# A change to a kernel

A Trainium2 kernel in Tile. Each change is traced through the code before it is run; then its result is given, and at the end why.

## The inputs

From the reference program:

~~~python
D_MODEL = 2048
BATCH = 1
SEQ = 512
DEPTH = 2
DEC_BATCH = 8
DEC_SEQ = 8
PAST_LEN = 4096
PAGE_SIZE = 128
N_META = 16
N_EVEN = (DEPTH + 1) // 2
N_ODD = DEPTH // 2
MIX_W = D_MODEL // 2
W_A = MIX_W
CONV_W = 31
S5_WIDTH = MIX_W
S5_GROUP = 16
S5_GROUPS = S5_WIDTH // S5_GROUP
S5_STATE = 64
W_C = MIX_W
M_HEADS = 4
M_DK = W_C // M_HEADS
M_DV = W_C // M_HEADS
M_CHUNK = 64
W_D = MIX_W
R_K = 64
R_HEADS = W_D // R_K
R_DECAY_LORA = 64
R_A_LORA = 64
R_SHIFT_SIZES = (W_D, W_D, W_D, R_DECAY_LORA, R_A_LORA)
R_SHIFT_COLS = sum(R_SHIFT_SIZES)
EVEN_SIZES = (W_A, W_A, W_A, S5_WIDTH, S5_WIDTH)
EVEN_IN = sum(EVEN_SIZES)
ODD_SIZES = (W_C, W_C, W_C, W_C, M_HEADS, M_HEADS, W_C, R_SHIFT_COLS, W_D)
ODD_IN = sum(ODD_SIZES)
LN_EPS = 1e-5
R_LN_EPS = 64e-5
ALPHA = (2 * DEPTH) ** 0.25
BETA = (8 * DEPTH) ** -0.25
kernel_name = 'hybrid_conv_s5_mlstm_rwkv7_step'
_first_inputs = setup_inputs
_narrow_inputs = setup_inputs
~~~

## The kernel

This version passes the check below. Parts that the changes do not touch are left out, as marked.

~~~python
import math
from collections import deque
from contextlib import ExitStack, contextmanager
import numpy as np
import concourse.bacc as bacc
import concourse.bass as bass
import concourse.tile as tile
from concourse import bass_utils, mybir
F32 = mybir.dt.float32
F32R = mybir.dt.float32r
I32 = mybir.dt.int32
AF = mybir.ActivationFunctionType
OP = mybir.AluOpType
# ... lines 14 to 16 left out
NT = 592
# ... lines 18 to 25 left out
def _consts():
    p = np.arange(128)
# ... lines 28 to 30 left out
    c["bones"] = (p[:, None] // 64 == p[None, :] // 64)
    c["eye16"] = (p[:, None] % 16 == np.arange(16)[None, :])
    s = p % 64
    t = np.arange(64)
    lt, le = s[:, None] < t[None, :], s[:, None] <= t[None, :]
    same = s[:, None] // 8 == t[None, :] // 8
    c["gmask"] = np.concatenate([lt, le], 1)
    c["smask"] = np.concatenate([lt & same, le & same], 1)
    c["n0"] = (p[:, None] % 16 == np.arange(16)[None, :])
    c["blk"] = (p[:, None] // 16 == np.arange(8)[None, :])
    c["off"] = c["bones"] & (s[:, None] // 16 < (p % 64)[None, :] // 16)
    c["blk4"] = (s[:, None] // 16 == np.arange(4)[None, :])
    c["sq8"] = (s[:, None] // 8 == np.arange(8)[None, :])
    c["cmat"] = np.eye(128) - c["bones"] / 64.0
    c["dmask"] = 200.0 * (p[:, None] > p[None, :])
    tok = 464 + p
    tcol = 512 + np.arange(80)
# ... lines 48 to 54 left out
    c["rreset"] = np.broadcast_to(reset, (128, 128))
# ... lines 56 to 62 left out
    for h in range(4):
        s4[h, h] = 1
    c["sel4"] = s4.reshape(128, 512)
    term = p % 32 // 8
    low = np.stack([term == 1, term == 2], 1).astype(np.float32)
    c["low"], c["sign"] = low, 1 - 2 * low
    base = ("ident", "ones", "bones", "eye16")
    rw = ("gmask", "smask", "n0", "blk", "blk4", "off", "sq8", "cmat", "rreset")
    f = lambda ks: _pack([(k, np.asarray(c[k], np.float32)) for k in ks])
    return f(base), f(rw), f([k for k in c if k not in base + rw])
def _stripes(w):
    k, n = w.shape
    return np.ascontiguousarray(w.reshape(k // 128, 128, n // 128, 128).transpose(2, 1, 0, 3))
def _cols(v):
    return v.reshape(-1, 128).T
def _gp(v):
    v = v.reshape((32, 2, 64) + v.shape[2:])
    v = np.moveaxis(v, 0, 2)
    return v.reshape((128, 32) + v.shape[3:])
def _pack(parts):
    at, out, n = {}, [], 0
    for k, v in parts:
        v = v.reshape(v.shape[0], -1)
        if v.shape[0] < 128:
            v = np.concatenate([v, np.zeros((128 - v.shape[0], v.shape[1]), np.float32)], 0)
        at[k] = (n, n + v.shape[1])
        n += v.shape[1]
        out.append(v)
    return np.ascontiguousarray(np.concatenate(out, 1)), at
def layout(x):
    x = {k: np.asarray(v) for k, v in x.items()}
# ... lines 94 to 96 left out
    (a["cst"], ca), (a["cst1"], ca1), (a["cst2"], ca2) = _consts()
    a["par0"], p0 = _pack([
        ("convw", x["a_conv_w"][0].T.reshape(8, 128, 31).transpose(1, 0, 2)),
        ("convb", _cols(x["a_conv_b"][0])),
        ("alng", _cols(x["a_ln_g"][0])),
        ("alnb", _cols(x["a_ln_b"][0])),
        ("glub", _cols(x["s5_glu_b"][0])),
        ("lng", _cols(x["ev_ln_g"][0])),
        ("lnb", _cols(x["ev_ln_b"][0])),
    ])
    a["par5"], p5 = _pack([
# ... lines 108 to 112 left out
    a["s5b"] = np.ascontiguousarray(np.stack([
        _gp(x["s5_b_re"][0]), _gp(x["s5_b_im"][0]),
        _gp(x["s5_c_re"][0].transpose(0, 2, 1)), _gp(x["s5_c_im"][0].transpose(0, 2, 1))]))
    a["s5x0"] = np.ascontiguousarray(np.stack(
        [_gp(x[k][0].transpose(1, 2, 0)) for k in ("state_ssm_re", "state_ssm_im")], 1))
    a["par1"], p1 = _pack([
        ("hng", _cols(x["m_hn_g"][0])),
        ("mu", _cols(x["r_mu"][0])),
        ("w0", _cols(x["r_w0"][0])),
        ("a0", _cols(x["r_a0"][0])),
        ("kk", _cols(x["r_kk"][0])),
        ("ka", _cols(x["r_ka"][0])),
        ("rk", _cols(x["r_rk"][0].reshape(-1))),
        ("rlng", _cols(x["r_ln_g"][0])),
        ("rlnb", _cols(x["r_ln_b"][0])),
        ("lng", _cols(x["od_ln_g"][0])),
        ("lnb", _cols(x["od_ln_b"][0])),
        ("shift", x["state_rwkv_shift"][0].T.reshape(25, 128, 8).transpose(1, 0, 2)),
        ("igb", x["m_ig_b"][0][:, None]),
        ("fgb", x["m_fg_b"][0][:, None]),
        ("m0", x["state_mlstm_m"][0].T),
        ("n0", x["state_mlstm_n"][0].reshape(8, 4, 2, 128).transpose(3, 1, 2, 0)),
    ])
    a["w2a2"] = np.ascontiguousarray(np.stack([np.concatenate([x[k][0]] * 2, 0) for k in ("r_w2", "r_a2")], 1))
# ... lines 137 to 147 left out
    a["w_m"] = _stripes(np.concatenate([w[:, 0:4096], w[:, 4104:5128]], 1))
    wg = np.zeros((2048, 128), np.float32)
    wg[:, 0:4], wg[:, 32:36] = w[:, 4096:4100], w[:, 4100:4104]
    a["w_g"] = _stripes(wg)
    a["w_r"] = _stripes(w[:, 5128:9352])
    a["w_oo"] = _stripes(x["od_w_out"][0])
    return a, dict(c=ca, c1=ca1, c2=ca2, p0=p0, p5=p5, p1=p1)
OUTS = {
    "yT": (2048, 576),
    "o_conv": (1024, 9, 30),
    "o_ssm": (128, 2, 32, 9),
    "o_mc": (9, 4, 128, 2, 256),
    "o_mn": (4, 128, 2, 9),
# ... lines 161 to 183 left out
        return lambda out, *a, **kw: (self, fn, out, a, kw)
AP = bass.AP
def delay(p, e):
# ... lines 187 to 194 stand in the diff
        if fn == "transpose":
            return 0.12
        return n / 2400 + 0.003 if ins[0].dtype == F32R else max(n / 600 + 0.01, 0.11 + n / 1050)
    n = max([n] + [math.prod(z.shape[1:]) for z in ins])
    cols = sum(z.shape[1:] == (1,) for z in ins) * (n > 1)
# ... lines 200 to 209 left out
class Weave:
    def __init__(self, K, banks):
        nc = K.nc
        self.K, self.free = K, dict(banks)
        self.T, self.V, self.A, self.G, self.D = (Engine(*z) for z in (
            ("T", nc.tensor), ("V", nc.vector), ("A", nc.scalar), ("G", nc.gpsimd), ("D", nc.sync)))
        self.now = dict.fromkeys("TVAGD", 0.0)
# ... lines 217 to 221 left out
    def ready(self, op):
# ... lines 223 to 225 left out
        for z in ins + [out]:
            f, p = self.done.get(z.name, (0.0, e))
            t = max(t, f + delay(p, e))
        for p, f in self.used.get(out.name, {}).items():
            t = max(t, f + (delay(p, e) if p != e else 0.0))
        if out.name not in self.done and out.space != DRAM:
# ... lines 232 to 234 left out
            if len(ring) >= n:
                for p, f in self.used.get(ring[-n], {}).items():
                    t = max(t, f + (delay(p, e) if p != e else 0.0))
        return t, ins
    def emit(self, op, start, ins):
        eng, fn, out, a, kw = op
        e = eng.name
        if e == "D":
            self.now[e] = start + 0.06
            n = math.prod(out.shape) * 4
# ... lines 245 to 259 left out
    def run(self, threads):
        ths = [[p, g, None, None] for p, g in sorted(threads, key=lambda z: z[0])]
        while ths:
            moved = False
            for th in list(ths):
                while th[2] is None or th[2][0] != "op":
                    if th[2] is None:
                        value = None
                    elif th[2][0] == "if":
                        if not th[2][1]():
                            break
                        value = None
                    else:
                        tag = th[2][1]
# ... lines 274 to 278 left out
                    try:
                        y = th[1].send(value)
                    except StopIteration:
                        ths.remove(th)
# ... lines 283 to 285 left out
                    if callable(y):
                        th[2] = ("if", y)
                    elif isinstance(y, str):
                        th[2] = ("get", y)
                    else:
                        th[2] = ("op", y) + self.ready(y)
            ops = [th for th in ths if th[2][0] == "op"]
            if not ops:
                assert moved or not ths, "no thread can go on"
                continue
# ... lines 296 to 302 stand in the diff
def straight(K, gen):
    value = None
    while True:
        try:
# ... lines 307 to 315 left out
def both(*gens):
    out = {}
    while len(out) < len(gens):
        for i, g in enumerate(gens):
# ... lines 320 to 325 left out
class Lazy(dict):
# ... lines 327 to 337 left out
def setup(nc, tc, es, I, at):
    K = Ctx()
    K.nc, K.tc, K.I, K.at = nc, tc, I, at
    K.cp = es.enter_context(tc.tile_pool(name="cp", bufs=1))
    K.ps = es.enter_context(tc.tile_pool(name="ps", bufs=4, space=PSUM))
    K.dr = es.enter_context(tc.tile_pool(name="dr", bufs=1, space=DRAM))
    K.wp = es.enter_context(tc.tile_pool(name="wp", bufs=4))
    K.xp = es.enter_context(tc.tile_pool(name="xp", bufs=16))
    K.cst = cst = K.cp.tile([128, I["cst"].shape[1]], F32, name="cst")
    K.c = {k: cst[:, a:b] for k, (a, b) in at["c"].items()}
# ... lines 348 to 350 left out
    with K.tc.tile_pool(name="sp", bufs=3, reuse_waits="tile") as K.sp:
        yield
def bc(ap, shape):
    return ap.to_broadcast(shape)
def split(K, x, H, L, e=None):
    K.nc.scalar.copy(H, x)
    (e or K.nc.vector).tensor_tensor(L, x, H.bitcast(F32), op=OP.subtract)
# ... lines 358 to 361 left out
def resident(K, pool, W, s):
    out = {}
    for k0 in korder(16)[::4]:
        raw = K.wp.tile([128, 4, 128], F32, name="wraw", bufs=3)
        K.nc.sync.dma_start(raw, W[s, :, k0:k0 + 4, :])
        H, L = (pool.tile([128, 4, 128], F32R, name=m, bufs=14) for m in ("w3h", "w3l"))
        split(K, raw, H, L)
        for i in range(4):
            out[k0 + i] = H[:, i], L[:, i]
    return out
def dense_s(K, ws, rhs, span):
    a, b = span
    out = [accs(K, [span])[0] for _ in ws]
    for i, k in enumerate(korder(16)):
        H, L = rhs[k]
        for o, w in zip(out, ws):
            wh, wl = w[k]
            for ww, x, st, sp in ((wh, H, i == 0, False), (wh, L, False, False), (wl, H, False, i == 15)):
                K.nc.tensor.matmul(o, ww, x[:, a:b], start=st, stop=sp)
    return out
def dense(K, W, s, nk, rhs, spans):
    return run(dense_g(K, W, s, nk, rhs, spans))
def dense_g(K, W, s, nk, rhs, spans):
# ... lines 385 to 387 left out
    for i0 in range(0, nk, n):
        k0 = order[i0]
        raw = K.wp.tile([128, n, 128], F32, name="wraw", bufs=3)
        nc.sync.dma_start(raw, W[s, :, k0:k0 + n, :])
        wh, wl = (K.wp.tile([128, n, 128], F32R, name=m, bufs=2) for m in ("wh", "wl"))
        split(K, raw, wh, wl, nc.vector)
        for kk in range(n):
            k, i = k0 + kk, i0 + kk
            H, L = rhs[k]
# ... lines 397 to 402 left out
def side(K, tag="sps"):
    return K.ss.tile([128, 512], F32, name=tag, bufs=K.banks[tag])
@contextmanager
def banks(K, **n):
    K.banks = n
    with K.tc.tile_pool(name="ss", bufs=1, space=PSUM, reuse_waits="tile") as K.ss:
# ... lines 409 to 411 left out
        self.K, self.n, self.spans = K, n, spans
# ... lines 413 to 436 left out
        nc, V, f = self.K.nc, self.K.nc.vector, 1.0 / (128 * self.n)
# ... lines 438 to 440 left out
        V.scalar_tensor_tensor(v, q, f, t, op0=OP.mult, op1=OP.subtract)
        nc.scalar.activation(v, v, AF.Sqrt, bias=self.eps)
        V.tensor_scalar(c, p, f, None, op0=OP.mult)
        V.reciprocal(v, v)
        return c, v
def exp_acc(K, pool, x, shape, tag=None, bufs=1):
# ... lines 447 to 450 left out
    V = nc.vector
    V.tensor_scalar(x, x, -87.0, 88.0, op0=OP.max, op1=OP.min)
    V.tensor_scalar(n, x, math.log2(math.e), 12582912.0, op0=OP.mult, op1=OP.add)
    V.tensor_scalar(n, n, 12582912.0, None, op0=OP.subtract)
# ... lines 455 to 459 left out
    V.tensor_scalar(e, n, 127.0, 8388608.0, op0=OP.add, op1=OP.mult)
    V.scalar_tensor_tensor(x, x, 1.0, e.bitcast(F32), op0=OP.add, op1=OP.mult)
def s5_setup(K, pool):
    nc, V = K.nc, K.nc.vector
    S = Ctx()
    sh = [128, 32]
    T = lambda name, shape=sh: pool.tile(shape, F32, name="s5" + name, bufs=1)
    A = lambda name, shape: pool.tile(shape, F32, name="s5" + name, tag="s5a", bufs=4)
    tt = lambda o, a, b, op: V.tensor_tensor(o, a, b, op=op)
    par = T("par", [128, K.I["par5"].shape[1]])
    nc.sync.dma_start(par, K.I["par5"])
    P = {k: par[:, a:b] for k, (a, b) in K.at["p5"].items()}
    dt, mag, th = T("dt"), T("mag"), T("th")
# ... lines 473 to 479 left out
    V.tensor_scalar(n, n, 12582912.0, None, op0=OP.subtract)
    c1 = 6.28125
    c2 = float(np.float32(np.round((2 * math.pi - c1) * 2 ** 20) / 2 ** 20))
# ... lines 483 to 521 left out
    V.tensor_scalar(am, ar, 1.0, None, op0=OP.subtract)
# ... lines 523 to 561 left out
    nc, G = K.nc, K.nc.gpsimd
# ... lines 563 to 568 left out
    G.tensor_tensor(w0, rr, br, op=OP.mult)
    G.tensor_tensor(t, ri, bi, op=OP.mult)
    G.tensor_tensor(w0, w0, t, op=OP.subtract)
    G.tensor_tensor(w1, rr, bi, op=OP.mult)
    G.tensor_tensor(t, ri, br, op=OP.mult)
    G.tensor_tensor(w1, w1, t, op=OP.add)
# ... lines 575 to 590 left out
    nc, G = K.nc, K.nc.gpsimd
# ... lines 592 to 610 left out
def s5_tables(K, pool, S, j):
    nc, G = K.nc, K.nc.gpsimd
    gs = slice(4 * j, 4 * j + 4)
    sh = [128, 4, 9, 16]
    ca0, ca1, t = (pool.tile(sh, F32, name="s5t" + k, tag="s5a", bufs=4) for k in "abc")
    cr, ci = (bc(z[:, gs, None, :], sh) for z in (S.cr, S.ci))
    pr, pi, npi = (bc(z[:, gs, :, None], sh) for z in (S.pr, S.pi, S.npi))
    G.tensor_tensor(ca0, cr, pr, op=OP.mult)
    G.tensor_tensor(t, ci, pi, op=OP.mult)
    G.tensor_tensor(ca0, ca0, t, op=OP.subtract)
    G.tensor_tensor(ca1, cr, npi, op=OP.mult)
    G.tensor_tensor(t, ci, pr, op=OP.mult)
    G.tensor_tensor(ca1, ca1, t, op=OP.subtract)
# ... lines 624 to 630 left out
        for r, ca in enumerate((ca0, ca1)):
# ... lines 632 to 636 left out
    G.tensor_tensor(dm, bc(K.c["eye16"][:32, None, :], [32, 4, 16]), bc(S.dd[:32, gs, None], [32, 4, 16]), op=OP.mult)
# ... lines 638 to 647 left out
def s5_out(K, pool, S, j, ub, yb):
    nc = K.nc
    gl = slice(4 * (j % 4), 4 * (j % 4) + 4)
    ca, m1 = s5_tables(K, pool, S, j)
# ... lines 652 to 682 left out
def silu2(K, pool, acc, spans, name, nt=NT, bufs=3):
    nc = K.nc
    off = spans[0][0]
# ... lines 686 to 691 left out
def spill(K, dst, m, nt=NT):
# ... lines 693 to 695 left out
def operand(K, x):
    H, L = (K.xp.tile([128, NT], F32R, name=n)[:, :x.shape[1]] for n in ("xh", "xl"))
    split(K, x, H, L)
    return H, L
def reload(K, src, nt=NT):
# ... lines 701 to 707 left out
    nc, V, I, spans = K.nc, K.nc.vector, K.I, SPAN0
# ... lines 709 to 734 left out
def layer0(K, O):
    nc, tc, I = K.nc, K.tc, K.I
    V = nc.vector
    spans = SPAN0
    pool = lambda name, bufs=1: tc.tile_pool(name=name, bufs=bufs, reuse_waits="tile")
    with pool("l0") as p0, stage(K), banks(K, sps=4):
        X = Lazy(lambda k: reload(K, [I["xT"][k]])[0])
        first = both(*[dense_g(K, I["w_e"], 24 + j, 16, X, spans) for j in range(2)])
        nc.sync.dma_start(K.cst, I["cst"])
        par = p0.tile([128, I["par0"].shape[1]], F32, name="par0")
        nc.sync.dma_start(par, I["par0"])
        P = {k: par[:, a:b] for k, (a, b) in K.at["p0"].items()}
        with pool("ln0") as pl, pool("cc", 8) as pc, pool("zs", 2) as pz:
            N = ColNorm(K, pl, 8, spans)
# ... lines 749 to 787 left out
            with pool("cb", 32) as cb, pool("p2", 2) as p2:
# ... lines 789 to 793 left out
                for j in range(8):
# ... lines 795 to 800 left out
                    H, L = pair()
# ... lines 802 to 808 left out
                for j in range(8):
                    sz = gate(ZA[j])
                    H, L = mix()
# ... lines 812 to 816 left out
                for j in range(8):
# ... lines 818 to 820 left out
                    H, L = pair()
# ... lines 822 to 828 left out
                for j in range(8):
# ... lines 830 to 834 left out
                    t = p2.tile([128, NT], F32, name="ct")
# ... lines 836 to 838 left out
                    H, L = mix()
                    V.tensor_tensor(sz, sz, t, op=OP.mult)
                    split(K, sz, H, L)
                    M.append((H, L))
        K.lnb0 = K.cp.tile([128, 16], F32, name="lnb0")
# ... lines 844 to 846 left out
def out_proj(K, W, M, res, P, spans, y=None, nxt=None, bias=None):
    nc, V, G, A = K.nc, K.nc.vector, K.nc.gpsimd, K.nc.scalar
# ... lines 849 to 851 left out
    with K.tc.tile_pool(name="op", bufs=1, reuse_waits="tile") as po:
        N = ColNorm(K, po, 16, spans)
        R, XS = [], []
        def add(j, acc, sp, e=None):
            r, sl = R[j], cols(sp)
            V.tensor_tensor(r[:, sl], XS[j][:, sl], acc, op=OP.add)
            if e:
                N.add(j, r, sl, e)
        for j in range(16):
            xs = po.tile([128, nt], F32, name="xs", bufs=3)
            nc.sync.dma_start(xs, res[j][:, s0:])
            if bias is not None:
                V.tensor_scalar(xs, xs, bias[:, j:j + 1], ALPHA, op0=OP.add, op1=OP.mult)
                if j > 0:
                    G.tensor_tensor(xs, xs, N.c, op=OP.subtract)
            elif j > 0:
                V.scalar_tensor_tensor(xs, xs, ALPHA, N.c, op0=OP.mult, op1=OP.subtract)
# ... lines 869 to 873 left out
            if j < 13:
                for p, sp in zip(dense(K, W, j, 16, M, spans), spans):
                    add(j, p, sp)
                if j == 0:
                    N.shift(r)
                    G.tensor_tensor(r, r, N.c, op=OP.subtract)
                N.add(j, r)
        ws = [resident(K, po, W, j) for j in (13, 14, 15)]
# ... lines 882 to 884 left out
        def norm(i):
            sl = cols(spans[i])
            mean, rstd = N.finish(i)
            for n, j in enumerate(korder(16)):
                r, g = R[j][:, sl], P["lng"][:, j:j + 1]
                G.tensor_tensor(r, r, mean, op=OP.subtract)
# ... lines 891 to 895 left out
        def operands(i):
            sl = cols(spans[i])
            for j in korder(16):
                if j not in X1:
                    X1[j] = [K.xp.tile([128, NT], F32R, name=n) for n in ("xh", "xl")]
                H, L = (z[:, sl] for z in X1[j])
                r, b = R[j][:, sl], P["lnb"][:, j:j + 1]
                A.activation(H, r, AF.Identity, bias=b)
                V.scalar_tensor_tensor(L, r, b, H.bitcast(F32), op0=OP.add, op1=OP.subtract)
# ... lines 905 to 916 left out
        for j in korder(16):
            XD[j] = K.dr.tile([128, NT], F32, name="xd", bufs=16)
            A.dma_start(XD[j], R[j])
# ... lines 920 to 926 stand in the diff
    def __init__(self, W, s, spans, then):
        self.W, self.s, self.spans, self.then = W, s, spans, then
def dense_threads(K, w, jobs, X):
    q = Ctx()
    q.raw, q.w, q.acc, q.nraw, q.nw = deque(), deque(), deque(), 0, 0
    order = korder(16)
    def loads():
        for job in jobs:
# ... lines 935 to 937 left out
            for i0 in range(0, 16, 4):
                yield lambda: q.nraw < 3
                q.nraw += 1
                raw = K.wp.tile([128, 4, 128], F32, name="wraw", bufs=3)
                yield w.D.dma_start(raw, job.W[job.s, :, order[i0]:order[i0] + 4, :])
                q.raw.append((raw, job, i0))
        q.raw.append(None)
    def splits():
        while True:
            yield lambda: q.raw and (q.nw < 2 or q.raw[0] is None)
            item = q.raw.popleft()
# ... lines 949 to 951 left out
            raw, job, i0 = item
            q.nw += 1
            wh, wl = (K.wp.tile([128, 4, 128], F32R, name=m, bufs=2) for m in ("wh", "wl"))
            yield w.A.copy(wh, raw)
            yield w.V.tensor_tensor(wl, raw, wh.bitcast(F32), op=OP.subtract)
            q.nraw -= 1
            q.w.append((wh, wl, job, i0))
    def products():
        while True:
# ... lines 961 to 965 left out
            wh, wl, job, i0 = item
# ... lines 967 to 970 left out
            for kk in range(4):
                i = i0 + kk
                H, L = X[order[i]]
                for ww, x, st, sp in ((wh, H, i == 0, False), (wh, L, False, False), (wl, H, False, i == 15)):
# ... lines 975 to 979 left out
    def results():
        while True:
# ... lines 982 to 985 left out
            yield from item[0].then(item[1])
    return q, loads(), splits(), products(), results()
def shift_mix(K, w, pool, P, i, acc, sh, out):
    V, A, G = w.V, w.A, w.G
    x = pool.tile([128, NC], F32, name="rx", bufs=1)
    d = pool.tile([128, NC], F32, name="rd", bufs=6)
    yield A.copy(x[:, 0:16], acc[0][:, 0:16])
    yield A.copy(x[:, 64:344], acc[0][:, 16:296])
    yield A.copy(x[:, 344:640], acc[1])
# ... lines 995 to 997 left out
    yield A.activation(d, x, AF.Copy, scale=P["mu1"][:, i:i + 1])
# ... lines 999 to 1001 left out
        yield V.scalar_tensor_tensor(o, prev, mu, o, op0=OP.mult, op1=OP.add)
    yield G.memset(d[:, 16:17], 0.0)
    yield G.tensor_copy(sh[:, i, :], x[:, 575::8])
    out.append(d)
def rwkv_setup(K, pool, P):
    nc, G = K.nc, K.nc.gpsimd
    R = Ctx()
    R.hw0, R.ha0 = pool.tile([128, 8], F32, name="rhw0", bufs=1), pool.tile([128, 8], F32, name="rha0", bufs=1)
    nc.vector.tensor_scalar(R.hw0, P["w0"], 0.5, None, op0=OP.mult)
    nc.vector.tensor_scalar(R.ha0, P["a0"], 0.5, None, op0=OP.mult)
    z = lambda name, shape: pool.tile(shape, F32, name=name, bufs=1)
# ... lines 1013 to 1021 stand in the diff
    W = 320
# ... lines 1023 to 1031 stand in the diff
    j1 = slice(j, j + 1)
    Q = R.q[2 * j + g] = Ctx()
    kk, q, sg, a = hp("kk"), hp("q"), hp("sg"), hp("a")
    yield V.tensor_scalar(kk, k, P["kk"][:, j1], None, op0=OP.mult)
    yield A.square(q, kk)
    for i, (o, hb) in enumerate(((sg, R.hw0), (a, R.ha0))):
        p, rows = (yield "sps")[:, :W], HALVES[i]
        yield T.matmul(p, R.wh[:, i], R.LA[:, i, cs_], start=True, stop=False)
        yield T.matmul(p, R.wl[rows, i], R.LA[rows, i, cs_], start=False, stop=True)
# ... lines 1041 to 1048 stand in the diff
    for i in range(2):
        z = q[:, 160 * i:160 * i + 160]
        yield V.reciprocal(z, z)
    yield tt(V, kk, kk, q, OP.mult)
# ... lines 1053 to 1055 left out
    for ch in range(5):
        m = c["rreset"][:, 64:128] if (g == 1 and ch == 4) else c["rreset"][:, 0:64]
        sl = slice(64 * ch, 64 * ch + 64)
        yield V.tensor_tensor_scan(cum[:, sl], m, sg[:, sl], 0.0, op0=OP.mult, op1=OP.add)
    yield tt(V, sg, cum, sg, OP.subtract)
    yield A.activation(sg, sg, AF.Exp, scale=-ED)
    dec = hp("dec")
    yield A.activation(dec, cum, AF.Exp, scale=-ED)
    yield A.activation(cum, cum, AF.Exp, scale=ED)
    Q.dend = pool.tile([128, 13], F32, name="rdend", bufs=4)
    yield G.tensor_copy(Q.dend[:, 0:5], dec[:, 63::64])
    if g == 1:
        yield G.tensor_copy(Q.dend[:, 5:13], dec[:, 263::8])
    yield tt(V, sg, kk, sg, OP.mult)
    yield tt(G, dec, r, dec, OP.mult)
    yield tt(V, kk, kk, a, OP.mult)
# ... lines 1072 to 1078 stand in the diff
    Q.z = kk, q, sg, a, cum, dec
def rwkv_back(K, w, pool, P, R, j, g):
    T, V, A, G, c = w.T, w.V, w.A, w.G, K.c1
    W = 320
    tt = lambda e, o, a, b, op: e.tensor_tensor(o, a, b, op=op)
    hp = lambda name: pool.tile([128, W], F32, name="rh", bufs=8)
    c5 = lambda z: z.rearrange("p (c t) -> p c t", t=64)
    Q = R.q[2 * j + g]
    kk, q, sg, a, cum, dec = Q.z
    Q.AR = AR = pool.tile([128, 5, 2, 64], F32, name="rar", bufs=2)
    yield A.copy(AR[:, :, 0], c5(sg))
    yield A.copy(AR[:, :, 1], c5(dec))
    for s in HALVES:
        yield tt(V, R.B[s, :, s], c5(kk[s]), c5(cum[s]), OP.mult)
    for s in HALVES:
        yield tt(V, R.Kh[s, :, s], c5(a[s]), c5(cum[s]), OP.mult)
    for s in HALVES:
        yield A.copy(R.V[s, :, s], c5(Q.bon[s]))
    R.nfront += 1
    Q.gm = gm = pool.tile([128, 5, 2, 128], F32, name="rgm", bufs=2)
    for c0 in (0, 2, 4):
        n = min(2, 5 - c0)
        p = yield "sps"
        for ch in range(c0, c0 + n):
            for i, src in enumerate((R.B, R.Kh)):
                yield T.matmul(p[:, 256 * (ch - c0) + 128 * i:256 * (ch - c0) + 128 * i + 128], src[:, ch],
                               AR[:, ch].rearrange("p a t -> p (a t)"), start=True, stop=True)
        m = c["smask"] if (g == 1 and c0 == 4) else c["gmask"]
        x = 2 * n
        yield tt(V, gm[:, c0:c0 + n].rearrange("p c i x -> p (c i) x"),
                 p[:, :128 * x].rearrange("p (c x) -> p c x", x=128), bc(m[:, None, :], [128, x, 128]), OP.mult)
        w.give("sps")
    Q.U = U = gm[:, :, 0, 0:64]
    dg4, dg = hp("dg4"), pool.tile([128, 5, 16], F32, name="rdg", bufs=1)
    b4 = lambda z: z.rearrange("p c (b t) -> p c b t", t=16)
    yield tt(V, b4(c5(dg4)), b4(U), bc(c["blk4"][:, None, :, None], [128, 5, 4, 16]), OP.mult)
    yield V.tensor_reduce(dg, c5(dg4).rearrange("p c (b t) -> p c t b", t=16), axis=AX.X, op=OP.add)
    Q.masked = True
    cd = K.dr.tile([8, 1280], F32, name="rcd", bufs=2)
    yield w.D.dma_start(cd.rearrange("b (r x) -> (b r) x", r=16), dg.rearrange("p c t -> p (c t)"))
    cf = pool.tile([128, 16, 5, 16], F32, name="rcf", bufs=1)
# ... lines 1120 to 1127 stand in the diff
        t = pool.tile([128, 5, 16], F32, name="rnt", bufs=1)[:, :, :n]
        yield tt(G, t, cf[:, 0:n, :, n].rearrange("p s c -> p c s"), bc(N[:, :, n:n + 1], [128, 5, n]), OP.mult)
        yield tt(G, N[:, :, 0:n], N[:, :, 0:n], t, OP.subtract)
    Q.N = N
def rwkv_inverse(K, w, pool, P, R, j, g):
    T, V, A, G, c = w.T, w.V, w.A, w.G, K.c1
    Q = R.q[2 * j + g]
    U, gm = Q.U, Q.gm
    tt = lambda e, o, a, b, op: e.tensor_tensor(o, a, b, op=op)
    lv = lambda name: pool.tile([128, 4, 128], F32, name="rlv", bufs=NLV)
# ... lines 1138 to 1141 left out
    c4 = lambda p: p.rearrange("p (c x) -> p c x", c=4)
    E, m16, mx = lv("e"), lv("m16"), one("rmx")
    for s in HALVES:
# ... lines 1145 to 1156 stand in the diff
        w.give("sps")
        tok.append(t)
    R.ntoks += 1
    yield lambda: hasattr(Q, "N")
    for ch in range(5):
        o = mx if ch == x else m16[:, ch - c0]
        yield tt(G, o.rearrange("p (b t) -> p b t", t=16), bc(Q.N[:, ch, None, :], [128, 8, 16]),
                 bc(c["blk"][:, :, None], [128, 8, 16]), OP.mult)
    def prod(lhs, rhs):
        p = yield "sps"
# ... lines 1167 to 1169 left out
    H, Gt = R.H[(2 * j + g) % 2], pool.tile([128, 5, 64], F32, name="rgt_", bufs=2)
    Q.H, Q.G = H, Gt
    rhs = gm[:, :, 0]
    ZT, X0 = lv("zt"), lv("x0")
    p = yield from prod(E, m16)
    yield A.copy(flat(ZT), p)
    w.give("sps")
    p = yield from prod(m16, rhs[:, four])
    yield A.copy(flat(X0), p)
    w.give("sps")
    p = (yield "sps")[:, :128]
    yield T.matmul(p, mx, rhs[:, x], start=True, stop=True)
    for s in HALVES:
        yield V.tensor_copy(H[s, x, s], p[s, 0:64])
    yield A.copy(Gt[:, x], p[:, 64:128])
    w.give("sps")
    X = X0
    for i in range(2):
        Y = lv("x")
        p = yield from prod(ZT, X)
        yield tt(V, flat(Y), flat(X0), p, OP.subtract)
        w.give("sps")
        X = Y
    p = c4((yield from prod(ZT, X)))
    for s in HALVES:
        yield tt(V, H[s, four, s], X0[s, :, 0:64], p[s, :, 0:64], OP.subtract)
    yield tt(V, Gt[:, four], X0[:, :, 64:128], p[:, :, 64:128], OP.subtract)
    w.give("sps")
    Q.ready = True
def rwkv_chain(K, w, pool, P, R, j, g):
    T, V, A = w.T, w.V, w.A
    Q = R.q[2 * j + g]
    small = lambda name: pool.tile([128, 128], F32, name=name, bufs=2)
    if g == 0:
        R.S = None
    AR, gm, dend = Q.AR, Q.gm, Q.dend
    for ch in range(5 - g):
        meta = g == 0 and ch == 0
        S = R.S
        Kt, Vt = (Q.tok[ch][:, i] for i in range(2))
# ... lines 1210 to 1215 left out
        for s in HALVES:
# ... lines 1217 to 1226 left out
        yield T.matmul(p, Kt, Vt, start=True, stop=False)
        yield T.matmul(p, Q.H[:, ch], q, start=False, stop=True)
        R.S = S1 = small("rs")
# ... lines 1230 to 1234 left out
        if g == 1 and ch == 3:
            for s in HALVES:
                yield w.D.dma_start(K.O["o_rs"][j, s, 0, :], S1[s, s])
        if not meta:
            yield T.matmul(qy[:, 64:128], q, Q.G[:, ch], start=False, stop=True, skip_group_check=True)
            yield A.copy(Q.Y[:, 64 * ch:64 * ch + 64], qy[:, 64:128])
        w.give("qy")
        R.ntok -= 1
    R.chained += 1
def rwkv_samples(K, w, pool, P, R, j):
    T, V, A, G, c = w.T, w.V, w.A, w.G, K.c1
    Q = R.q[2 * j + 1]
    tt = lambda o, a, b, op: V.tensor_tensor(o, a, b, op=op)
    small = lambda name: pool.tile([128, 128], F32, name=name, bufs=1)
    Kt, Vt = (Q.tok[4][:, i] for i in range(2))
    AR, gm = Q.AR, Q.gm
    def spread(x):
        xm = pool.tile([128, 8, 64], F32, name="rxm", bufs=1)
        for s in HALVES:
            yield tt(xm[s], bc(x[s, None, s], [64, 8, 64]), bc(c["sq8"][s, :, None], [64, 8, 64]), OP.mult)
# ... lines 1255 to 1257 left out
    yield w.D.dma_start(sc, K.I["rs0"][j])
# ... lines 1259 to 1261 left out
    for i in range(2):
        for s in HALVES:
            yield G.tensor_copy(sb[s, :, s], sc[s, 4 * i:4 * i + 4])
        p = (yield "sps")[:, :64]
# ... lines 1266 to 1268 left out
        yield A.copy(qs[:, :, 4 * i:4 * i + 4], p.rearrange("p (b a t) -> p a b t", b=4, a=2))
        w.give("sps")
    qsf = qs.rearrange("p a b t -> p a (b t)")
    y = Q.Y[:, 256:320]
    QT = R.QT[2]
    p = (yield "sps")[:, :128]
    yield T.matmul(p, Vt, gm[:, 4, 1], start=True, stop=True)
    for s in HALVES:
        yield tt(QT[s, s], p[s, 0:64], qsf[s, 0], OP.add)
    yield tt(y, p[:, 64:128], qsf[:, 1], OP.add)
    w.give("sps")
    xm = yield from spread(Vt)
    p = (yield "sps")[:, :128]
# ... lines 1282 to 1284 left out
    w.give("sps")
    p = yield "sps"
    yield T.matmul(p, Kt, xm, start=True, stop=True)
    yield tt(scf, scf, p, OP.add)
    w.give("sps")
    p = (yield "sps")[:, :64]
    yield T.matmul(p, q, Q.G[:, 4], start=True, stop=True)
    yield tt(y, y, p, OP.add)
    w.give("sps")
    xm = yield from spread(q)
    p = yield "sps"
    yield T.matmul(p, Q.H[:, 4], xm, start=True, stop=True)
    yield tt(scf, scf, p, OP.add)
    w.give("sps")
    yield tt(sc, sc, bc(Q.dend[:, 5:13, None], [128, 8, 64]), OP.mult)
    yield w.D.dma_start(K.O["o_rs"][j, :, 1:9, :], sc)
    R.ntok -= 1
    R.sampled += 1
def rwkv_norm(K, w, pool, P, R, j, g, dst):
    T, V, A = w.T, w.V, w.A
    j1 = slice(j, j + 1)
# ... lines 1306 to 1319 stand in the diff
    for i in range(2):
        z = sq[:, n // 2 * i:n // 2 * i + n // 2]
        yield V.reciprocal(z, z)
    yield V.scalar_tensor_tensor(y, y, P["rlng"][:, j1], sq, op0=OP.mult, op1=OP.mult)
    yield V.scalar_tensor_tensor(y, y, P["rlnb"][:, j1], Q.bon[:, sl], op0=OP.add, op1=OP.add)
    yield w.D.dma_start(dst[:, 256 * g:256 * g + n], y)
def silu2_w(w, t, acc, spans):
    off = spans[0][0]
    for p, (a, b) in zip(acc, spans):
        sl = slice(a - off, b - off)
# ... lines 1330 to 1332 left out
def out_gate(K, w, pool, j, OG):
# ... lines 1334 to 1338 left out
    def prod(acc):
        yield from silu2_w(w, sz, acc, SPAN1)
        yield w.V.scalar_tensor_tensor(og, og, 1.0, sz, op0=OP.add, op1=OP.mult)
        d = K.dr.tile([128, 576], F32, name="mx", bufs=24)
        yield w.D.dma_start(d, og)
        OG.append(d)
    return [Job(K.I["w_m"], 24 + j, SPAN1, gate), Job(K.I["w_m"], 32 + j, SPAN1, prod)]
def rwkv_gate(K, w, pool, j, YR, MR):
    def prod(acc):
        y, sz = (pool.tile([128, 576], F32, name="rgt", bufs=2) for _ in range(2))
        yield w.D.dma_start(y, YR[j])
        yield from silu2_w(w, sz, acc, SPAN1)
        yield w.V.scalar_tensor_tensor(sz, sz, 0.5, y, op0=OP.mult, op1=OP.mult)
        d = K.dr.tile([128, 576], F32, name="mx", bufs=24)
        yield w.D.dma_start(d, sz)
        MR.append(d)
    return Job(K.I["w_r"], 25 + j, SPAN1, prod)
def rwkv_gate_g(K, pool, X, j, YR):
    y = pool.tile([128, 576], F32, name="rgt", bufs=4)
    K.nc.sync.dma_start(y, YR[j])
    sz = silu2(K, pool, (yield from dense_g(K, K.I["w_r"], 25 + j, 16, X, SPAN1)), SPAN1, "rgt", 576, 4)
    K.nc.vector.scalar_tensor_tensor(sz, sz, 0.5, y, op0=OP.mult, op1=OP.mult)
    return sz
def rwkv(K, P, X, YR, OG, MR, first):
    nc, tc, I = K.nc, K.tc, K.I
    E = mybir.EngineType
    side_banks = dict(sps=2, qy=1, cp=1)
    with tc.tile_pool(name="rw", bufs=1, reuse_waits="tile") as pool, banks(K, **side_banks), \
            tc.manual_schedule(engines=MANUAL):
        cst = pool.tile([128, I["cst1"].shape[1]], F32, name="cst1")
        nc.sync.dma_start(cst, I["cst1"])
        K.c1 = {k: cst[:, a:b] for k, (a, b) in K.at["c1"].items()}
        R = rwkv_setup(K, pool, P)
        sh = pool.tile([128, 25, 9], F32, name="rsh")
        R.LA = pool.tile([128, 2, NC], F32R, name="rla")
        R.rkv, R.q = {}, {}
        R.mixed, R.ntok, R.ntoks, R.chained, R.sampled, R.normed, R.nfront = 0, 0, 0, 0, 0, 0, 0
        w = Weave(K, dict(side_banks, acc=0))
        def lora(acc):
            l = []
            yield from shift_mix(K, w, pool, P, 24, acc, sh, l)
            l = l[0]
            yield w.A.activation(l[0:64], l[0:64], AF.Tanh)
            for i, s in enumerate(HALVES):
                yield w.A.copy(R.LA[s, i], l[s])
                yield w.V.tensor_tensor(R.LA[HALVES[1 - i], i], l[s], R.LA[s, i].bitcast(F32), op=OP.subtract)
        def mixed(i, j):
            return lambda acc: shift_mix(K, w, pool, P, 8 * i + j, acc, sh, R.rkv.setdefault(j, []))
        def jobs():
# ... lines 1388 to 1390 left out
            for j in range(8):
                for i in range(3):
                    if i == j == 0:
                        continue
                    while R.mixed > 5:
                        if n < 8:
                            yield from out_gate(K, w, pool, n, OG)
# ... lines 1398 to 1405 left out
            for j in range(n, 8):
                yield from out_gate(K, w, pool, j, OG)
# ... lines 1408 to 1412 left out
        def fronts():
            for n, (j, g) in enumerate(groups):
                yield lambda: len(R.rkv.get(j, [])) == 3 and R.nfront >= n and R.normed >= n - 3
                yield from rwkv_front(K, w, pool, P, R, j, g)
        def backs():
            for n, (j, g) in enumerate(groups):
                yield lambda: n in R.q and hasattr(R.q[n], "z") and R.chained >= n - 1 and R.sampled >= (n - 1) // 2 \
                    and R.ntoks >= n
                yield from rwkv_back(K, w, pool, P, R, j, g)
        def inverses():
            for n, (j, g) in enumerate(groups):
                yield lambda: n in R.q and hasattr(R.q[n], "masked")
                yield from rwkv_inverse(K, w, pool, P, R, j, g)
        def chains():
            for n, (j, g) in enumerate(groups):
                yield lambda: n in R.q and hasattr(R.q[n], "ready") and R.normed >= n - 1
                R.q[n].Y = pool.tile([128, 320], F32, name="ry", bufs=2)
                yield from rwkv_chain(K, w, pool, P, R, j, g)
        def samples():
            for j in range(8):
                n = 2 * j + 1
                yield lambda: n in R.q and hasattr(R.q[n], "Y")
                yield from rwkv_samples(K, w, pool, P, R, j)
        def norms():
            for n, (j, g) in enumerate(groups):
# ... lines 1438 to 1440 left out
                yield from rwkv_norm(K, w, pool, P, R, j, g, YR[-1])
# ... lines 1442 to 1448 left out
def parts(K, pool, x, i):
    v = x[:, NP + 32 * i:NP + 32 * i + 32].rearrange("p (s t) -> p s t", t=8)
    o = pool.tile([128, 128], F32, name="mpa", bufs=4)[:x.shape[0]]
    sh = [x.shape[0], 4, 4, 8]
    K.nc.gpsimd.tensor_copy(o.rearrange("p (s q t) -> p s q t", q=4, t=8), bc(v[:, :, None, :], sh))
    return o
def mlstm_gates(K, pool, P, X):
    nc, V, A, T, c = K.nc, K.nc.vector, K.nc.scalar, K.nc.tensor, K.c2
    g = Ctx()
    row = lambda name, tag="mt": pool.tile([4, NT], F32, name=name, tag=tag, bufs=9 if tag == "mt" else 1)
    tt = lambda o, a, b, op: V.tensor_tensor(o, a, b, op=op)
# ... lines 1460 to 1468 left out
    V.tensor_scalar(u, e, 2.0, None, op0=OP.add)
# ... lines 1470 to 1476 left out
    V.scalar_tensor_tensor(s, s, 1.0, e, op0=OP.add, op1=OP.mult)
    V.tensor_scalar(s, s, -2.0, None, op0=OP.mult)
    V.scalar_tensor_tensor(fx, fx, 0.0, s, op0=OP.min, op1=OP.add)
# ... lines 1480 to 1504 left out
        for i, t0 in enumerate((0, 128, 256, 384, 464)):
# ... lines 1506 to 1515 left out
def mlstm_head(K, pool, P, g, h, X, og, nst):
    nc, V, A, T, G, c = K.nc, K.nc.vector, K.nc.scalar, K.nc.tensor, K.nc.gpsimd, K.c2
    tt = lambda e, o, a, b, op: e.tensor_tensor(o, a, b, op=op)
# ... lines 1519 to 1545 left out
    for i, t0 in enumerate((0, 128, 256, 384, 464)):
# ... lines 1547 to 1565 left out
    for i, (s0, o0, n) in enumerate(TB + ((464, 496, 80),)):
# ... lines 1567 to 1572 left out
        V.scalar_tensor_tensor(t[:, :dn], cmb[:, o0:o0 + dn], av, mask, op0=OP.subtract, op1=OP.max)
# ... lines 1574 to 1579 left out
    n0 = P["n0"].rearrange("p (h b s) -> p h b s", h=4, b=2)[:, h]
    for b in range(2):
        tt(V, qi[:, b], qT[b][:, 512:576], inb, OP.mult)
        tt(V, qn[:, b].rearrange("p (s t) -> p s t", t=8), qi[:, b].rearrange("p (s t) -> p s t", t=8),
           bc(n0[:, b, :, None], [128, 8, 8]), OP.mult)
# ... lines 1585 to 1597 left out
    for b in range(2):
        A.copy(co[:, b], pc[b][:, 0:256])
        V.tensor_copy(nst[:, h, b, 0:1], pc[b][:, 256:257])
    nc.sync.dma_start(K.O["o_mc"][0, h], co)
    for s in range(8):
# ... lines 1603 to 1609 left out
        rows = slice(32 * (s % 4), 32 * (s % 4) + 24)
        for b in range(2):
            p = side(K)[:, :258]
            T.matmul(p, kS[rows, s // 4, 128 * b:128 * b + 128], vS[rows, s // 4], start=True, stop=True)
            V.scalar_tensor_tensor(c0[:, b], c0[:, b], deb[:, s:s + 1], p[:, 0:256], op0=OP.mult, op1=OP.add)
            V.scalar_tensor_tensor(nst[:, h, b, 1 + s:2 + s], n0[:, b, s:s + 1], deb[:, s:s + 1], p[:, 256:257],
# ... lines 1616 to 1619 left out
    for x in range(3):
        p = side(K)
        for i, (s0, o0, n) in enumerate(TB):
# ... lines 1623 to 1626 left out
        if x < 2:
            A.copy(hs[x][:, 0:512], p)
            A.copy(hs[x][:, 512:576], pB[:, 64 * x:64 * x + 64])
# ... lines 1630 to 1633 left out
    A.activation(dn, dn, AF.Square, scale=LN_EPS ** 0.5)
    sq = [big("sq") for _ in range(2)]
    for i in range(2):
# ... lines 1637 to 1640 left out
        for x in range(2):
            V.scalar_tensor_tensor(hs[x][:, sl], p, -1.0 / 256, hs[x][:, sl], op0=OP.mult, op1=OP.add)
            A.square(sq[x][:, sl], hs[x][:, sl])
        p = side(K)[:, :288]
        for x in range(2):
            T.matmul(p, ones, sq[x][:, sl], start=(x == 0), stop=(x == 1))
# ... lines 1647 to 1649 left out
    for x in range(2):
        V.scalar_tensor_tensor(hs[x], hs[x], P["hng"][:, 2 * h + x:2 * h + x + 1], dn, op0=OP.mult, op1=OP.mult)
        o = big("og")
        nc.sync.dma_start(o, og[2 * h + x])
        V.scalar_tensor_tensor(hs[x], hs[x], 0.25, o, op0=OP.mult, op1=OP.mult)
    return hs
def mlstm(K, P, X, OG, YR, MR):
    nc, tc, I = K.nc, K.tc, K.I
    with tc.tile_pool(name="ml", bufs=1, reuse_waits="tile") as pool, banks(K, sps=4):
        cst = pool.tile([128, I["cst2"].shape[1]], F32, name="cst2")
        nc.sync.dma_start(cst, I["cst2"])
        K.c2 = {k: cst[:, a:b] for k, (a, b) in K.at["c2"].items()}
        nst = pool.tile([128, 4, 2, 9], F32, name="mnst")
        g = mlstm_gates(K, pool, P, X)
        MC = []
        for h in range(4):
            hs = mlstm_head(K, pool, P, g, h, X, OG, nst)
            if h < 3:
# ... lines 1668 to 1673 left out
        return dict(zip(korder(16), M))
def layer1(K, X, XD, first):
    nc, tc, I = K.nc, K.tc, K.I
    with tc.tile_pool(name="l1", bufs=1, reuse_waits="tile") as pl:
        par = pl.tile([128, I["par1"].shape[1]], F32, name="par1")
        nc.sync.dma_start(par, I["par1"])
        P = {k: par[:, a:b] for k, (a, b) in K.at["p1"].items()}
# ... lines 1681 to 1684 left out
        with stage(K):
            M = mlstm(K, P, X, OG, YR, MR)
            with banks(K, sps=4):
                out_proj(K, I["w_oo"], M, XD, P, SPAN1, K.O["yT"], bias=K.lnb0)
def program(nc, tc, I, O, at):
    with ExitStack() as es:
        K = setup(nc, tc, es, I, at)
        K.O = O
        layer1(K, *layer0(K, O))
def kernel(**inputs):
    arr, at = layout(inputs)
    nc = bacc.Bacc("TRN2", target_bir_lowering=False, num_devices=1)
    I = {k: nc.dram_tensor(k, v.shape, F32, kind="ExternalInput").ap() for k, v in arr.items()}
    O = {k: nc.dram_tensor(k, s, F32, kind="ExternalOutput").ap() for k, s in OUTS.items()}
    with tile.TileContext(nc, schedule_with_timeline_sim=True) as tc:
        program(nc, tc, I, O, at)
# ... lines 1701 to 1703 left out
~~~

## The check

Each version is built for the chip and then run in the instruction-level simulator with its race detector on. The run must end, and the outputs must be finite and agree with the reference within bounds. A version can fail by a data race, a semaphore race, a deadlock, NaN or inf, wrong values, a read of memory that it has not written, or a refusal by the build. The simulator fills memory that was never written with NaN and refuses most reads of bytes that still belong to an earlier tile. Tile gives a tile its slot at its first write; tiles of one tag take their slots in the order in which the code first writes them, while other ready work may be reordered; a deadlock over slots is found when the kernel is built.

## Change 1, to the kernel above

~~~diff
--- before.py
+++ after.py
@@ -187,8 +187,8 @@
     if p == e:
         return {"G": 0.1, "D": 2.0}.get(e, 0.0)
     if e == "T":
-        return {"A": 0.3, "V": 0.23, "G": 0.2}.get(p, 1.2)
-    return {"T": 0.2, "G": 0.08, "D": 1.2}.get(p, 0.14)
+        return {"A": 0.3, "V": 0.23, "G": 0.2}.get(p, 1.2) + MT
+    return {"T": 0.2, "G": 0.08, "D": 1.2}.get(p, 0.14) + (MV if e == "V" else MA)
 def cost(e, fn, out, ins):
     n = math.prod(out.shape[1:])
     if e == "T":
@@ -296,7 +296,7 @@
             start = lambda th: max(self.now[th[2][1][0].name], th[2][2])
             first = min(ops, key=start)
             t0, e = start(first), first[2][1][0].name
-            th = min((th for th in ops if th[2][1][0].name == e and start(th) <= t0 + 0.06), key=lambda th: th[0])
+            th = min((th for th in ops if th[2][1][0].name == e and start(th) <= t0 + WIN), key=lambda th: th[0])
             _, op, _, ins = th[2]
             self.emit(op, start(th), ins)
             th[2] = None
@@ -920,7 +920,8 @@
     return X1, XD, list(zip(acc0, acc1))
 NC = 640
 MANUAL = {mybir.EngineType.SP, mybir.EngineType.PE, mybir.EngineType.DVE, mybir.EngineType.Activation, mybir.EngineType.Pool}
-NLV = 5
+NTOK, NBON, NLV = 7, 4, 5
+MT, MV, MA, WIN = 0.6, 0.05, 0.0, 0.05
 NZ = 6
 HALVES = (slice(0, 64), slice(64, 128))
 class Job:
@@ -1013,9 +1014,22 @@
     R.B, R.Kh, R.V = (z("rbd" + k, [128, 5, 128]) for k in "bkv")
     R.QT = [z("rqt%d" % i, [128, 128]) for i in range(3)]
     R.H = [z("rhh%d" % i, [128, 5, 128]) for i in range(2)]
+    R.bones, R.cmat = (pool.tile([128, 128], F32R, name="rc" + k, bufs=1) for k in "bc")
+    nc.scalar.copy(R.bones, K.c["bones"])
+    nc.scalar.copy(R.cmat, K.c1["cmat"])
     for t in [R.B, R.Kh, R.V] + R.QT + R.H:
         G.memset(t, 0.0)
     return R
+def exact_sum(K, w, pool, m, x):
+    n = x.shape[1]
+    H = pool.tile([128, 320], F32R, name="rhi", bufs=1)[:, :n]
+    L = x.bitcast(F32R)
+    yield w.A.copy(H, x)
+    yield w.G.tensor_tensor(L, x, H.bitcast(F32), op=OP.subtract)
+    p = (yield "sps")[:, :n]
+    yield w.T.matmul(p, m, H, start=True, stop=False)
+    yield w.T.matmul(p, m, L, start=False, stop=True)
+    return p
 def rwkv_front(K, w, pool, P, R, j, g):
     T, V, A, G, c = w.T, w.V, w.A, w.G, K.c1
     cs_ = slice(320 * g, 320 * g + 320)
@@ -1023,9 +1037,9 @@
     hp = lambda name: pool.tile([128, W], F32, name="rh", bufs=8)
     tt = lambda e, o, a, b, op: e.tensor_tensor(o, a, b, op=op)
     if g == 0:
-        raw = pool.tile([128, 2, 128], F32, name="rwr", bufs=1)
+        raw = pool.tile([128, 2, 128], F32, name="rwl", bufs=1)
         yield w.D.dma_start(raw, K.I["w2a2"][:, :, 128 * j:128 * j + 128])
-        R.wh, R.wl = (pool.tile([128, 2, 128], F32R, name=n, bufs=1) for n in ("rwh", "rwl"))
+        R.wh, R.wl = pool.tile([128, 2, 128], F32R, name="rwh", bufs=1), raw.bitcast(F32R)
         yield A.copy(R.wh, raw)
         yield tt(V, R.wl, raw, R.wh.bitcast(F32), OP.subtract)
     r, k, v = (z[:, cs_] for z in R.rkv[j])
@@ -1041,8 +1055,7 @@
         yield A.activation(o, p, AF.Tanh, scale=0.5, bias=hb[:, j1])
         w.give("sps")
         yield V.tensor_scalar(o, o, 0.5, 0.5, op0=OP.mult, op1=OP.add)
-    p = (yield "sps")[:, :W]
-    yield T.matmul(p, K.c["bones"], q, start=True, stop=True)
+    p = yield from exact_sum(K, w, pool, R.bones, q)
     yield A.sqrt(q, p)
     w.give("sps")
     yield V.tensor_scalar(q, q, 1e-12, None, op0=OP.max)
@@ -1072,7 +1085,7 @@
     yield V.tensor_scalar(a, a, -1.0, P["ka"][:, j1], op0=OP.add, op1=OP.mult)
     yield V.scalar_tensor_tensor(a, a, 1.0, k, op0=OP.add, op1=OP.mult)
     yield V.scalar_tensor_tensor(q, r, P["rk"][:, j1], a, op0=OP.mult, op1=OP.mult)
-    Q.bon = pool.tile([128, W], F32, name="rbon", bufs=4)
+    Q.bon = pool.tile([128, W], F32, name="rbon", bufs=NBON)
     yield A.copy(Q.bon, v)
     if g == 1:
         R.mixed -= 3
@@ -1120,8 +1133,7 @@
     yield w.D.dma_start(cf.rearrange("p r c t -> p (r c t)"), bc(cd[:, None, :], [8, 16, 1280]))
     N = pool.tile([128, 5, 16], F32, name="rn", bufs=2)
     yield G.tensor_copy(N, bc(c["n0"][:, None, :], [128, 5, 16]))
-    p = (yield "sps")[:, :W]
-    yield T.matmul(p, K.c["bones"], q, start=True, stop=True)
+    p = yield from exact_sum(K, w, pool, R.bones, q)
     yield tt(V, Q.bon, p, Q.bon, OP.mult)
     w.give("sps")
     for n in range(15, 0, -1):
@@ -1145,12 +1157,12 @@
         yield tt(G, E[:, :, s], U[:, four], bc(c["off"][:, None, s], [128, 4, 64]), OP.mult)
     Q.tok = tok = []
     for ch in range(5):
-        yield lambda: R.ntok < 7
+        yield lambda: R.ntok < NTOK
         R.ntok += 1
         p = yield "sps"
         for i, src in enumerate((R.Kh, R.V, R.B)):
             yield T.transpose(p[:, 128 * i:128 * i + 128], src[:, ch], K.c["ident"])
-        t = pool.tile([128, 2, 128], F32, name="rtok", bufs=7)
+        t = pool.tile([128, 2, 128], F32, name="rtok", bufs=NTOK)
         yield A.copy(t.rearrange("p i x -> p (i x)"), p[:, 0:256])
         for s in HALVES:
             yield A.copy(U[s, ch], p[s, 256 + s.start:256 + s.stop])
@@ -1306,14 +1318,12 @@
     Q = R.q[2 * j + g]
     sl = slice(64 - 64 * g, 320)
     y, n = Q.Y[:, sl], 256 + 64 * g
-    yc = (yield "sps")[:, :n]
-    yield T.matmul(yc, K.c1["cmat"], y, start=True, stop=True)
+    yc = yield from exact_sum(K, w, pool, R.cmat, y)
     yield A.copy(y, yc)
     w.give("sps")
-    sq = pool.tile([128, 320], F32, name="rsq")[:, :n]
+    sq = pool.tile([128, 320], F32, name="rh", bufs=8)[:, :n]
     yield A.square(sq, y)
-    p = (yield "sps")[:, :n]
-    yield T.matmul(p, K.c["bones"], sq, start=True, stop=True)
+    p = yield from exact_sum(K, w, pool, R.bones, sq)
     yield V.tensor_scalar(sq, p, 1.0 / 64, R_EPS, op0=OP.mult, op1=OP.add)
     w.give("sps")
     yield A.sqrt(sq, sq)
~~~

### Trace

1. The diff, hunk by hunk.
 - `delay`: adds `MT` to cross-engine delays into T, and `MV` or `MA` into the others. It feeds only `ready`.
 - `run`: window 0.06 becomes `WIN`.
 - Constants: `NTOK, NBON, NLV = 7, 4, 5` and `MT, MV, MA, WIN = 0.6, 0.05, 0.0, 0.05`.
 - `rwkv_setup`: new F32R tiles `rcb`, `rcc`, filled by ScalarE copies.
 - `exact_sum`: new; tag `rhi`, [128, 320] F32R, one buffer; overwrites `x` with its low part; one `sps` bank.
 - `rwkv_front`: raw tile named `rwl`; `R.wl` becomes a bitcast of it. One product goes through `exact_sum`.
 - `rbon` and `rtok` take named constants.
 - `rwkv_back`: one product through `exact_sum`.
 - `rwkv_norm`: two products through `exact_sum`; `sq` moves from tag `rsq` to `rh` with 8 buffers.

2. Constants. `NTOK` is 7, and the old literals were `R.ntok < 7` and `bufs=7`. `NBON` is 4 as before, and `NLV` stays 5. `MT`, `MV` and `MA` are module names read when `delay` is called, long after import. They can change emission order only. Data dependences are still recorded from the emitted instructions, so changed order alone creates no unordered access. Order can, however, matter for slots (steps 8 and 9).

3. Space in bytes per partition. Added: `rcb` and `rcc`, 512 each, and `rhi`, 1280: 2304. Removed: one of the three 1024-byte weight tiles (raw, high, low become raw and high) and `rsq`, 1280: 2304. The net is zero.

4. Does destroying `x` harm a later reader? In the front, `q` is rewritten by `A.sqrt(q, p)`. In the back, `q` holds r·rk·a; after the sum the printed code uses only `Q.bon` from `p`. In the norm, `A.copy(y, yc)` rewrites exactly the columns destroyed, and `sq` is rewritten by `V.tensor_scalar(sq, p, ...)`. The output `y` is read only after that. No old value is needed again.

5. Arithmetic and shapes. `H` is the F32R copy, `L = x - H.bitcast(F32)` is the remainder, and both products go to one bank with `start=True` then `False`. Widths: front and back 320; norm g=0 uses columns 64 to 320, 256 wide; g=1 uses 0 to 320. Each fits `rhi` and a 512-column bank. The Trainium skill states that a start product clears the bits and the next adds, which gives M·(H+L). Entries of `bones` are 0 and 1; entries of `cmat` are 63/64 and -1/64 on the diagonal blocks. All have few mantissa bits, so the F32R copies lose nothing. Both matrices are symmetric, so the lhsT transpose changes nothing.
 The stale-data question for the norm: at g=1 columns 256 to 320 come from `rwkv_samples`, the rest from `rwkv_chain`. The condition that starts the norm is left out, and the diff does not alter it.

6. Legality. The GpSimd subtraction reads `x` and `H` and writes `L`, all in SBUF; the PSUM result `p` is read by ScalarE and VectorE only. The skill forbids GpSimd PSUM, and that is respected. The subtraction is elementwise on the same bytes, each element read before its own position is written. Both matmul operands are F32R: `R.bones` or `R.cmat` with `H` or `L`. The last writer of every `L` byte read by the PE writes through the F32R view. The Trainium skill does not say how a builder judges a float32 tile viewed as float32r. Bitcasts of slices already appear in `R.LA[s, i].bitcast(F32)`.

7. `R.wl` in place. For j=0, the DMA fills raw, `A.copy(R.wh, raw)` reads it, then V writes raw minus high over raw. Products for g=0 and g=1 read `R.wh` and `R.wl`. For j=1 the new `rwl` tile is first written by DMA after both fronts of j=0, since `fronts` runs groups in sequence. The view belongs to the same tile, so its reads hold the slot. At j=7 nothing follows. The constant tiles are filled after the `cst1` DMA; `K.c["bones"]` was loaded in layer 0.

8. Tag `rh`, eight slots. A front holds kk, q, sg, a, cum, dec: six. `R.nfront += 1` comes after the back has read kk, sg, a, cum and dec; q and `dg4` remain. The next front can then make six more: 8 at worst. One norm thread adds one `sq`. Is 9 reached? Only if `dg4` of group n is live while all six tiles of front n+1 are written. `dg4` ends at the `tensor_reduce`, soon after the gm products, while dec is written late in a front, behind two Tanh products, the sum and five scans. Normally the count is q, six and `sq`: 8. A ninth would wait on V's `tensor_reduce`, which does not read the norm's result. A tight fit, not shown to fail; it depends on the emission order.

9. Tag `rhi`, one slot, three threads (front, back, norm). Can thread 2 emit `A.copy(H2, ...)` before thread 1 emits its products on `H1`? The printed `ready` counts only emitted uses, and `exact_sum` has no counter, so yes. ScalarE then waits for a PE product. That product needs the earlier copy and an `sps` bank. If the bank's last reader is a ScalarE instruction placed behind `H2`, such as `A.sqrt(q, p)`, the wait closes a ring: deadlock. If the bank is already free, or V reads it last, PE proceeds and ScalarE resumes.
 So the failure needs an overlap of two sums and both `sps` banks held at that moment. Calls number 4 per group over 16 groups. The order depends on `MT`, `WIN`, thread priorities and left-out lines of `ready` and `run`, so it cannot be fixed here.

10. Races through `rhi` and `x`. Slot reuse waits on readers, and the PE reads of `L` precede the rewrites of `q`, `y` and `sq`, since these consume `p` or are ordered behind reads of the same tile. Bank handover stays with `w.give("sps")` after each reader: present after `A.sqrt`, after `Q.bon`, after `A.copy(y, yc)` and after `tensor_scalar`. No give is lost.

11. Weighing. Values, coverage, space and ordering all close. A real exposure is a slot deadlock, first over `rhi`, then over `rh`; it is possible on some emission orders, not certain on all. Against it stand the emission model, which delays competing writes, and a sum that takes its bank only after the copy and subtraction, so it is short. The riskiest new access for a pass is `A.copy(H, x)` on the single `rhi` slot, released by the GpSimd subtraction and `T.matmul(p, m, H, ...)`, which wait on nothing of the second thread. The forecast is a pass, with deadlock as the main alternative.

Verdict before the run: it passes the check (chance of passing: 59 in 100).

### Result

The version deadlocked.

~~~text
DeadlockException: Deadlock detected!
Tile rhi_14251 (needed by I-14254, InstTensorCopy from kernel.py::259) is waiting for a slot of tag 'rhi' (without tag= or offset=, a tile's tag is its name) of pool 'rw' (bufs=1); all of that tag's slots are held by rhi_14244.
Tile wraw_14320 (needed by I-14331, InstDMACopy from kernel.py::259) is waiting for a slot of tag 'wraw' (without tag= or offset=, a tile's tag is its name) of pool 'wp' (bufs=3); all of that tag's slots are held by wraw_14038, wraw_14119, wraw_14217.
Tile sps_14266 (needed by I-14279, InstMatmult from kernel.py::259) is waiting for a slot of tag 'sps' (without tag= or offset=, a tile's tag is its name) of pool 'ss' (bufs=2); all of that tag's slots are held by sps_14215, sps_14239.
If the tiles on a line above must be live at the same time, raise bufs= for their tag or give some of them another tag.
  line 1709, in kernel: with tile.TileContext(nc, schedule_with_timeline_sim=True) as tc:
~~~

## Why change 1 failed

Another version passed the same check. Against the failing version (the hunks that bear on the fault; 9 others are left out):

~~~diff
--- before.py
+++ after.py
@@ -1007,6 +1008,7 @@
 def rwkv_setup(K, pool, P):
     nc, G = K.nc, K.nc.gpsimd
     R = Ctx()
+    R.summing = False
     R.hw0, R.ha0 = pool.tile([128, 8], F32, name="rhw0", bufs=1), pool.tile([128, 8], F32, name="rha0", bufs=1)
     nc.vector.tensor_scalar(R.hw0, P["w0"], 0.5, None, op0=OP.mult)
     nc.vector.tensor_scalar(R.ha0, P["a0"], 0.5, None, op0=OP.mult)
@@ -1016,19 +1018,23 @@
     R.H = [z("rhh%d" % i, [128, 5, 128]) for i in range(2)]
     R.bones, R.cmat = (pool.tile([128, 128], F32R, name="rc" + k, bufs=1) for k in "bc")
     nc.scalar.copy(R.bones, K.c["bones"])
-    nc.scalar.copy(R.cmat, K.c1["cmat"])
+    cmat = pool.tile([128, 320], F32, name="rsq")[:, :128]
+    nc.sync.dma_start(cmat, K.I["cst1"][:, K.at["c1"]["cmat"][0]:])
+    nc.scalar.copy(R.cmat, cmat)
     for t in [R.B, R.Kh, R.V] + R.QT + R.H:
         G.memset(t, 0.0)
     return R
-def exact_sum(K, w, pool, m, x):
+def exact_sum(K, w, pool, R, m, x):
     n = x.shape[1]
-    H = pool.tile([128, 320], F32R, name="rhi", bufs=1)[:, :n]
-    L = x.bitcast(F32R)
+    yield lambda: not R.summing
+    R.summing = True
+    H, L = (pool.tile([128, 320], F32R, name=k, bufs=1)[:, :n] for k in ("rhi", "rlo"))
     yield w.A.copy(H, x)
     yield w.G.tensor_tensor(L, x, H.bitcast(F32), op=OP.subtract)
     p = (yield "sps")[:, :n]
     yield w.T.matmul(p, m, H, start=True, stop=False)
     yield w.T.matmul(p, m, L, start=False, stop=True)
+    R.summing = False
     return p
 def rwkv_front(K, w, pool, P, R, j, g):
     T, V, A, G, c = w.T, w.V, w.A, w.G, K.c1
@@ -1051,11 +1058,11 @@
     for i, (o, hb) in enumerate(((sg, R.hw0), (a, R.ha0))):
         p, rows = (yield "sps")[:, :W], HALVES[i]
         yield T.matmul(p, R.wh[:, i], R.LA[:, i, cs_], start=True, stop=False)
-        yield T.matmul(p, R.wl[rows, i], R.LA[rows, i, cs_], start=False, stop=True)
+        yield T.matmul(p, R.wl[rows], R.LA[rows, i, cs_], start=False, stop=True)
         yield A.activation(o, p, AF.Tanh, scale=0.5, bias=hb[:, j1])
         w.give("sps")
         yield V.tensor_scalar(o, o, 0.5, 0.5, op0=OP.mult, op1=OP.add)
-    p = yield from exact_sum(K, w, pool, R.bones, q)
+    p = yield from exact_sum(K, w, pool, R, R.bones, q)
     yield A.sqrt(q, p)
     w.give("sps")
     yield V.tensor_scalar(q, q, 1e-12, None, op0=OP.max)
@@ -1132,8 +1139,8 @@
     cf = pool.tile([128, 16, 5, 16], F32, name="rcf", bufs=1)
     yield w.D.dma_start(cf.rearrange("p r c t -> p (r c t)"), bc(cd[:, None, :], [8, 16, 1280]))
     N = pool.tile([128, 5, 16], F32, name="rn", bufs=2)
-    yield G.tensor_copy(N, bc(c["n0"][:, None, :], [128, 5, 16]))
-    p = yield from exact_sum(K, w, pool, R.bones, q)
+    yield G.tensor_copy(N, bc(K.c["eye16"][:, None, :], [128, 5, 16]))
+    p = yield from exact_sum(K, w, pool, R, R.bones, q)
     yield tt(V, Q.bon, p, Q.bon, OP.mult)
     w.give("sps")
     for n in range(15, 0, -1):
@@ -1318,12 +1325,12 @@
     Q = R.q[2 * j + g]
     sl = slice(64 - 64 * g, 320)
     y, n = Q.Y[:, sl], 256 + 64 * g
-    yc = yield from exact_sum(K, w, pool, R.cmat, y)
+    yc = yield from exact_sum(K, w, pool, R, R.cmat, y)
     yield A.copy(y, yc)
     w.give("sps")
-    sq = pool.tile([128, 320], F32, name="rh", bufs=8)[:, :n]
+    sq = pool.tile([128, 320], F32, name="rsq")[:, :n]
     yield A.square(sq, y)
-    p = yield from exact_sum(K, w, pool, R.bones, sq)
+    p = yield from exact_sum(K, w, pool, R, R.bones, sq)
     yield V.tensor_scalar(sq, p, 1.0 / 64, R_EPS, op0=OP.mult, op1=OP.add)
     w.give("sps")
     yield A.sqrt(sq, sq)
~~~

The deciding rule is Tile's. A tile takes its slot at first write and keeps it until its users are done. Here the engines in `MANUAL` also run in the order `Weave` emitted.

`exact_sum` allocates `rhi` with `bufs=1` from the front, back and norm threads. It yields between `w.A.copy(H, x)` and the two products, and takes an `sps` bank only after the copy. Another thread's copy can therefore be emitted while the first sum's products are not.

In the message, I-14254 waits for the slot of rhi_14244. I-14279, a matmul, waits for a bank while sps_14215 and sps_14239 hold both. The ring is likely this: ScalarE stops at I-14254; work that would free a bank, such as `A.sqrt(q, p)` or a Tanh, stands behind it or depends on it; PE stops at I-14279; and the product that releases rhi_14244 is that matmul or comes after it. The `wraw` line fits as fallout, since `w.A.copy(wh, raw)` also runs on ScalarE.

The cure is `yield lambda: not R.summing`, `R.summing = True`, and `R.summing = False` after the last product, with `R` passed at all four calls. The next `rhi` copy is then emitted only after both products of the previous sum. This removes the interleaving and does not merely silence the check.

On a chip. The build stops while the instructions are being ordered, so no program exists and nothing reaches a chip.

The trace in hindsight. Step 9 found the ring, including the missing counter and a ScalarE reader placed behind the second copy. Step 11 then went wrong: it said the instructions that release `rhi` "wait on nothing of the second thread". The product on `H` waits for a bank, and through ScalarE's order that bank can depend on the second copy. Step 9 itself was too narrow where it said that the failure needs both `sps` banks held, and that PE proceeds if the bank is free or V reads it last. If the second sum's products are emitted before the first's, PE waits in order for the second copy, which waits for the first's product on `H`, with no bank lacking; and a VectorE reader can itself stand behind work that waits on ScalarE.

Step 11 also leaned on "the emission model, which delays competing writes". The printed `self.used.get(ring[-n], {})` supplies no wait for the holder's products while they are not yet emitted, as step 9 had noted. Taking the bank after the copy was counted as safety, yet it means `rhi` is held while waiting for one of two banks. With four calls per group over 16 groups, an overlap was likely.

Step 8's worry over `rh` is not named by the message. The passing version drops that exposure by returning `sq` to `rsq`.

To carry over. When a helper run by several interleaved threads holds a single-slot tile across a yield and then asks for a second scarce slot, look for a gate that stops another thread's first write being emitted before the holder's last read. Without one, follow each in-order engine for a ring through both tags, and do not discount it because the hold is short.
